# A change to a kernel

A Trainium2 kernel in raw Bass. Each change is traced through the code before it is run; then its result is given, and at the end why.

## The inputs

From the reference program:

~~~python
D_MODEL = 1024
BATCH = 1
SEQ = 512
DEPTH = 2
GRID_W = 64
CTX_LEN = 256
N_EVEN = (DEPTH + 1) // 2
N_ODD = DEPTH // 2
D_FF = 4 * D_MODEL
N_MOD = 6
EPS = 1e-6
ML_DK = 128
ML_DV = 128
ML_HEADS = D_MODEL // (2 * ML_DV)
ML_QK = ML_HEADS * ML_DK
ML_W = ML_HEADS * ML_DV
ML_CHUNK = 128
GATE_CAP = 15.0
AT_DH = 64
AT_HEADS = D_MODEL // (2 * AT_DH)
AT_KV_HEADS = AT_HEADS // 4
AT_GROUP = AT_HEADS // AT_KV_HEADS
AT_W = AT_HEADS * AT_DH
AT_KV_W = AT_KV_HEADS * AT_DH
WINDOW = 128
AT_BLOCK = 128
ROPE_BASE = 10000.0
EV_SIZES = (ML_QK, ML_QK, ML_W, ML_W, 4 * ML_HEADS, AT_W, AT_KV_W, AT_KV_W)
P_EVEN = 2 * ML_QK + 2 * ML_W + 4 * ML_HEADS + AT_W + 2 * AT_KV_W
MIX_W = ML_W + AT_W
RW_HEAD = 64
RW_HEADS = D_MODEL // RW_HEAD
RW_DECAY_LORA = 64
RW_AAA_LORA = 64
RW_GATE_LORA = 160
RW_LN_EPS = 64e-5
kernel_name = 'hybrid_mlstm_swa_rwkv7_dit_trunk'
~~~

The reference program's inputs, by name, type and shape:

~~~text
x: float32 [1, 512, 1024]
c: float32 [1, 1024]
ctx: float32 [1, 256, 1024]
c_ctx: float32 [1024]
ada_w: float32 [2, 1024, 6144]
ada_b: float32 [2, 6144]
norm1_g: float32 [2, 1024]
norm2_g: float32 [2, 1024]
mlp_w1: float32 [2, 1024, 4096]
mlp_w2: float32 [2, 4096, 1024]
ev_w_in: float32 [1, 1024, 2832]
ev_b_in: float32 [1, 2832]
ev_w_out: float32 [1, 1024, 1024]
ml_f_bias: float32 [1, 2, 4]
ml_out_g: float32 [1, 512]
at_q_g: float32 [1, 64]
at_k_g: float32 [1, 64]
at_sink: float32 [1, 8]
rw_mu: float32 [1, 6, 2, 1024]
rw_w_rkv: float32 [1, 3, 1024, 1024]
rw_w0: float32 [1, 2, 1024]
rw_w1: float32 [1, 2, 1024, 64]
rw_w2: float32 [1, 2, 64, 1024]
rw_a0: float32 [1, 2, 1024]
rw_a1: float32 [1, 2, 1024, 64]
rw_a2: float32 [1, 2, 64, 1024]
rw_g1: float32 [1, 1024, 160]
rw_g2: float32 [1, 160, 1024]
rw_k_k: float32 [1, 1024]
rw_k_a: float32 [1, 1024]
rw_r_k: float32 [1, 16, 64]
rw_ln_g: float32 [1, 1024]
rw_ln_b: float32 [1, 1024]
rw_w_out: float32 [1, 1024, 1024]
~~~

## The kernel

This version passes the check below. Parts that the changes do not touch are left out, as marked.

~~~python
from contextlib import ExitStack
import numpy as np
import concourse.bass as bass
from concourse import mybir
F32 = mybir.dt.float32
F32R = mybir.dt.float32r
U32 = mybir.dt.uint32
ALU = mybir.AluOpType
ACT = mybir.ActivationFunctionType
AX = mybir.AxisListType
P = 128
D = 1024
KT = D // P
LC = 256
LAT = 512
# ... lines 16 to 22 left out
SEGS = ((0, LC), (LC, LAT))
CTX, LATS = SEGS
N_IN = 23
T_IN = 0
T_OUT0 = T_IN + N_IN
T_MLP0 = T_OUT0 + 8
T_V = T_MLP0 + 64
# ... lines 30 to 33 left out
T_G = T_R + 8
T_OUT1 = T_G + 2
T_MLP1 = T_OUT1 + 8
NT = T_MLP1 + 64
# ... lines 38 to 43 left out
VOFF, NV = offsets([("c", 16), ("ada_b", 96), ("g1", 16), ("g2", 16), ("b_in", N_IN), ("fb", 1),
# ... lines 45 to 51 left out
def trunk(nc, zin, wall, ada, pv, cm, cm0, cm1, lora2, g2w, out, z_dram, vt_dram, vk_dram,
          y_dram, mod_dram):
    ctx = ExitStack()
    with ctx:
# ... lines 56 to 60 left out
        z = at("z", 0, [P, KT, T])
        WR = at("WR", 24, [P, 2, KT, P])
        WH = at("WH", 32, [P, 2, KT, P], F32R)
        WL = at("WL", 40, [P, 2, KT, P], F32R)
# ... lines 65 to 69 left out
        RA = 62
        RB = RA + 48
        XH = at("XH", RA, [P, KT, T], F32R)
        XL = at("XL", RA + 24, [P, KT, T], F32R)
        ps = ctx.enter_context(nc.psum_tensor("ps", [P, 8, 512], F32))
        SILU = at("SILU", 51.0625, [P, 16])
        SG = at("SG", 52.625, [P, 32])
        ADA = at("ADA", RB + 27, [P, 4, 2, KT, P])
# ... lines 78 to 83 left out
        Q = at("Q", RB, [P, N_IN, T])
        H = at("H", RB + 69, [P, 4, T])
        CM0 = at("CM0", RB + 81, [P, C0OFF["nsel"]])
        N5 = at("N5", RA, [64, 5, T])
        R5 = at("R5", RA + 15, [64, 5, T])
        BC = at("BC", RA + 30, [64, T])
        GM = at("GM", RA + 33, [64, T])
        IG = at("IG", RA + 36, [64, T])
        LF = at("LF", RA + 39, [64, T])
        GX = at("GX", RA + 42, [P, T])
        GF = at("GF", RA + 45, [64, T])
        MM = at("MM", 52.75, [64, 8])
        KVT = at("KVT", RA + 15, [P, 8, P])
        KVK = at("KVK", RA + 19, [P, 8, P])
        EE = at("EE", RA + 23, [P, 4, P])
        IW = at("IW", RA + 25, [P, 4, P])
        FL = at("FL", RA + 27, [P, 4, P])
        WM = at("WM", RA + 29, [P, 4, P])
        QT = at("QT", RA + 31, [P, 4, P])
        VW = at("VW", RA + 33, [P, 4, P + 1])
        YM = at("YM", RA + 35.25, [P, 4, P])
        CT = at("CT", RA + 37.25, [P, 2, 4, P + 1])
        NR = at("NR", RA + 41.5, [P, 4, P])
        CS = at("CS", RA + 43.5, [P, 6, 64])
        CW = at("CW", RA + 45, [P, 6, 64])
        def vec(name, j=0, n=1):
            return PV[:, VOFF[name] + j:VOFF[name] + j + n]
        def vecd(name, j):
            return PV[:, bass.ds(j + VOFF[name], 1)]
        def cmat(name, n=128):
            return CM[:, COFF[name]:COFF[name] + n]
        def c0(name, a, n):
            return CM0[:, C0OFF[name] + a:C0OFF[name] + a + n]
        def c1(name, a, n):
            return CM1[:, C1OFF[name] + a:C1OFF[name] + a + n]
        ident, ones, bd = cmat("ident"), cmat("ones"), cmat("bd")
        consts_in = sem("consts_in")
        cm0_in = sem("cm0_in")
        ada_in = [sem(f"ada_in{j}") for j in range(4)]
        silu = sem("silu")
        ada_done, ada_row, rowt_in, mod_t = (sem("ada_done"), sem("ada_row"), sem("rowt_in"),
                                             sem("mod_t"))
        mod_out = sem("mod_out")
        mod_ready = sem("mod_ready")
        w_in = [sem("w_in0"), sem("w_in1")]
        w_hi, w_lo, tile_done = sem("w_hi"), sem("w_lo"), sem("tile_done")
        acc_lat, acc_ctx = sem("acc_lat"), sem("acc_ctx")
        n_sq, n_acc, n_stat, n_std = sem("n_sq"), sem("n_acc"), sem("n_stat"), sem("n_std")
        n_tm, n_h = sem("n_tm"), sem("n_h")
        x_hi, x_lo = sem("x_hi"), sem("x_lo")
        hid_sq, hid_hi, hid_lo = sem("hid_sq"), sem("hid_hi"), sem("hid_lo")
        out_done = sem("out_done")
        waits_seen = sem("waits_seen")
# ... lines 137 to 145 stand in the diff
                    for j in range(2):
                        b = t0 + peel + j
                        body(i * 2 + b, i + b // 2, i * 2 + (peel + j), b % 2)
            else:
                pairs = 0
            for m in range(peel + 2 * pairs, n):
                body(t0 + m, (t0 + m) // 2, m, (t0 + m) % 2)
        def load_weights(sp):
            def body(t, half, m, s):
                sp.wait_ge(w_hi, t - 1)
                sp.wait_ge(w_lo, t - 1)
                sp.dma_start(WR[:, s], wall[bass.ds(t, 1)].rearrange("a p k m -> (a p) k m")
                             ).then_inc(w_in[s], 16)
            def until(a, b):
                tile_loop(sp, a, b - a, body)
            until(2, T_OUT0 + 4)
            until(T_OUT0 + 4, T_OUT1 + 4)
            scan_sync(sp)
            post_sync(sp)
            until(T_OUT1 + 4, NT)
        def split_hi(t, half, s, first=False):
            nc.scalar.wait_ge(w_in[s], (half + 1) * 16)
            nc.scalar.activation(WH[:, s], WR[:, s], ACT.Copy).then_inc(w_hi, 1)
        def split_lo(t, half, s):
            nc.vector.wait_ge(w_in[s], (half + 1) * 16)
# ... lines 171 to 180 stand in the diff
                    pe.wait_ge(acc_lat, t - 1)
                if CTX in segs:
# ... lines 183 to 199 stand in the diff
            def body(t, half, m, s):
                act.wait_ge(tile_done, t + 1)
                if evict is not None:
                    evict(t, m, s)
                if not isinstance(t, int) or t + 2 < NT:
                    split_hi(t + 2, half + 1, s)
            lim = max(0, min(n, NT - 2 - t0))
            tile_loop(act, t0, lim, body, peel)
            for m in range(lim, n):
                body(t0 + m, (t0 + m) // 2, m, (t0 + m) % 2)
        def step_dve(dve, t0, n, evict, peel=0):
            def body(t, half, m, s):
                dve.wait_ge(tile_done, t + 1)
                if evict is not None:
                    evict(t, m, s)
                if not isinstance(t, int) or t + 2 < NT:
                    split_lo(t + 2, half + 1, s)
            lim = max(0, min(n, NT - 2 - t0))
            tile_loop(dve, t0, lim, body, peel)
            for m in range(lim, n):
                body(t0 + m, (t0 + m) // 2, m, (t0 + m) % 2)
        def ada_sync(sp, lo, hi):
            def group(g, slot):
                sp.dma_start(ADA[:, slot], ada[bass.ds(g * 2, 2)].rearrange(
                    "a p k m -> p a k m")).then_inc(ada_in[slot], 16)
            if lo == 0:
                for j in range(4):
                    group(j, j)
                lo = 4
            with sp.Fori(lo // 4, hi // 4) as i:
                for j in range(4):
                    sp.wait_ge(ada_done, i * 4 + (j - 3))
                    group(i * 4 + j, j)
        def ada_pe(pe, lo, hi):
            def group(i, j):
                pe.wait_ge(ada_in[j], i * 16 + 16)
                if not (isinstance(i, int) and j < 2):
                    pe.wait_ge(ada_row, i * 4 + (j - 1))
                for k in range(KT):
                    mm = nc.tensor.matmul(ps[0:2, 4 + j % 2, 0:256], SILU[:, 2 * k:2 * k + 2],
                                          ADA[:, j, :, k], start=k == 0, stop=k == KT - 1)
                mm.then_inc(ada_done, 1)
            if lo == 0:
                pe.wait_ge(silu, 3)
                for j in range(4):
                    group(0, j)
                lo = 4
            with pe.Fori(lo // 4, hi // 4) as i:
                for j in range(4):
                    group(i, j)
        def silu_act(act):
            act.wait_ge(consts_in, 32)
# ... lines 252 to 293 left out
        def norm_pe(pe, n, segs):
            pe.wait_ge(n_acc, 8 * n + 8)
            for sg in segs:
                mm = nc.tensor.matmul(ps[:, 6 if sg is LATS else 7, 0:sg[1]], ones,
# ... lines 298 to 302 left out
        def norm_act(act, n, segs, z_wait, split):
# ... lines 304 to 309 left out
            for k in range(KT):
# ... lines 311 to 318 left out
            for sg in segs:
                nc.scalar.activation(B["STD"][:, sg[0]:sg[0] + sg[1]],
                                     ps[:, 6 if sg is LATS else 7, 0:sg[1]], ACT.Sqrt,
                                     bias=CO[:, 64:65], scale=1.0 / D).then_inc(n_std, 1)
            if split:
                for k in range(KT):
                    act.wait_ge(n_h, 8 * n + k + 1)
                    nc.scalar.activation(XH[:, k, a:T], B["HF"][:, k % 2, a:T], ACT.Copy
# ... lines 327 to 330 left out
        def norm_dve(dve, n, segs, z_wait, x0, split):
# ... lines 332 to 338 left out
            for k in range(KT):
# ... lines 340 to 348 left out
            dve.wait_ge(n_std, NSTD[n] + len(segs))
# ... lines 350 to 352 left out
            for k in range(KT):
# ... lines 354 to 358 left out
                if split and k >= 2:
                    dve.wait_ge(x_hi, x0 + k - 1)
                    dve.wait_ge(x_lo, x0 + k - 1)
                for i, sg in enumerate(segs):
                    v = SEGS.index(sg)
# ... lines 364 to 372 left out
                if split:
                    dve.wait_ge(n_h, 8 * n + k + 1)
                    dve.wait_ge(x_hi, x0 + k + 1)
                    nc.vector.tensor_tensor(XL[:, k, a:T], B["HF"][:, k % 2, a:T],
                                            XH[:, k, a:T].bitcast(F32), ALU.subtract
                                            ).then_inc(x_lo, 1)
        NSTD = {0: 0, 1: 2, 2: 4, 3: 6}
        U = at("U", RB, [P, KT, T + 6])
        def in_act(t, m, s):
            nc.scalar.activation(q_lat(m), acc(s, LATS), ACT.Identity,
# ... lines 383 to 386 left out
        def q_lat(m):
            return Q[:, bass.ds(m, 1), LC:T]
        def q_ctx(m):
            return Q[:, bass.ds(m, 1), 0:LC]
        def res_dve(layer, gate, segs):
            def evict(t, m, s):
                nc.vector.wait_ge(acc_lat, t)
                for sg in segs:
                    v = SEGS.index(sg)
                    zz = z[:, bass.ds(m, 1), sg[0]:sg[0] + sg[1]].rearrange("p a t -> p (a t)")
                    nc.vector.scalar_tensor_tensor(
                        out=zz, in0=acc(s, sg),
                        scalar=MOD[:, layer, bass.ds(m + 8 * gate, 1), v:v + 1].rearrange(
                            "p a b -> p (a b)"), in1=zz, op0=ALU.mult, op1=ALU.add
                        ).then_inc(acc_lat if sg is LATS else acc_ctx, 1)
            return evict
        HH = at("HH", RB, [P, KT, T], F32R)
        HL = at("HL", RB + 24, [P, KT, T], F32R)
        HR = at("HR", RB + 48, [P, 2, T])
        HS_ = at("HS_", RB + 54, [P, 2, T])
        def mlp(eng, which, layer, t0, segs, c0_, x_ready):
            a = 0 if CTX in segs else LC
            def up_act(hb):
                def evict(t, m, s):
                    n = m + hb
                    if not isinstance(n, int) or n >= 2:
                        nc.scalar.wait_ge(hid_sq, n - 1)
                    if CTX in segs:
                        nc.scalar.activation(HR[:, s, 0:LC], acc(s, CTX), ACT.Relu
                                             ).then_inc(acc_ctx, 1)
                    nc.scalar.activation(HR[:, s, LC:T], acc(s, LATS), ACT.Relu
                                         ).then_inc(acc_lat, 1)
                    nc.scalar.wait_ge(hid_sq, n + 1)
                    nc.scalar.activation(hh(HH, m), HS_[:, s, a:T], ACT.Copy
                                         ).then_inc(hid_hi, 1)
                return evict
            def up_dve(hb):
                def evict(t, m, s):
                    n = m + hb
                    nc.vector.wait_ge(acc_lat, t + 1)
                    if not isinstance(n, int) or n >= 2:
                        nc.vector.wait_ge(hid_hi, n - 1)
                        nc.vector.wait_ge(hid_lo, n - 1)
                    nc.vector.tensor_tensor(HS_[:, s, a:T], HR[:, s, a:T], HR[:, s, a:T],
                                            ALU.mult).then_inc(hid_sq, 1)
                    nc.vector.wait_ge(hid_hi, n + 1)
                    nc.vector.tensor_tensor(hh(HL, m), HS_[:, s, a:T], hh(HH, m).bitcast(F32),
                                            ALU.subtract).then_inc(hid_lo, 1)
                return evict
            def hh(x, m):
                return x[:, bass.ds(m, 1), a:T].rearrange("p a t -> p (a t)")
            for g in range(4):
                hb = 32 * layer + 8 * g + 2 * 0
# ... lines 440 to 446 stand in the diff
                    step_act(eng, tu, 8, up_act(hb), peel=2 if hb == 0 else 0)
                    step_act(eng, td, 8, None)
                else:
                    step_dve(eng, tu, 8, up_dve(hb), peel=2 if hb == 0 else 0)
                    step_dve(eng, td, 8, res_dve(layer, 5, segs))
        ml_gx, ml_gf, ml_sc, ml_g, ml_nat = (sem("ml_gx"), sem("ml_gf"), sem("ml_sc"),
                                             sem("ml_g"), sem("ml_nat"))
        ml_colp, ml_col = sem("ml_colp"), sem("ml_col")
        ml_kvt, ml_tr, ml_kvk = sem("ml_kvt"), sem("ml_tr"), sem("ml_kvk")
        ml_bc, ml_exp, ml_w, ml_vw = sem("ml_bc"), sem("ml_exp"), sem("ml_w"), sem("ml_vw")
        ml_num, ml_cn, ml_y, ml_ct, ml_nr = (sem("ml_num"), sem("ml_cn"), sem("ml_y"),
                                             sem("ml_ct"), sem("ml_nr"))
        ml_init = sem("ml_init")
        fin_o, fin_y, fin_hi = sem("fin_o"), sem("fin_y"), sem("fin_hi")
        fin_lo = sem("fin_lo")
        ORDER = [(0, 2, 1), (2, 6, 7)]
        def ml_gates_act(act):
            act.wait_ge(acc_lat, N_IN)
            act.wait_ge(acc_ctx, N_IN)
            act.wait_ge(ml_sc, 1)
            nc.scalar.activation(GX[:], Q[:, 16], ACT.Tanh, bias=CO[:, 67:68], scale=1.0 / CAP
                                 ).then_inc(ml_gx, 1)
            act.wait_ge(ml_gx, 1)
            act.wait_ge(cm0_in, 48)
            act.dma_start(GF[:], GX[64:128]).then_inc(ml_gf, 16)
            act.wait_ge(ml_gf, 16)
            nc.scalar.activation(GM[:], GF[:], ACT.Exp, scale=-CAP).then_inc(ml_gx, 1)
            act.wait_ge(ml_gx, 2)
            nc.scalar.activation(BC[:], GM[:], ACT.Ln, bias=CO[0:64, 66:67]).then_inc(ml_gx, 1)
            act.wait_ge(ml_colp, 12)
            pcol = ps[:, 6:8].rearrange("p a b -> p (a b)")
            nc.scalar.activation(CW[:], pcol[:, 384:768].rearrange("p (c r) -> p c r", c=6),
                                 ACT.Exp).then_inc(ml_col, 1)
            nc.scalar.activation(CS[:], pcol[:, 0:384].rearrange("p (c r) -> p c r", c=6),
                                 ACT.Copy).then_inc(ml_col, 1)
        def ml_gates_dve(dve):
            nc.vector.tensor_scalar(CO[:, 67:68], vec("fb"), 1.0 / CAP, None, ALU.mult
                                    ).then_inc(ml_sc, 1)
            dve.wait_ge(ml_gx, 3)
            nc.vector.tensor_scalar(IG[0:32], GX[0:32], CAP, None, ALU.mult).then_inc(ml_sc, 1)
            nc.vector.tensor_scalar(LF[0:32], BC[0:32], -1.0, None, ALU.mult).then_inc(ml_sc, 1)
            for sg in SEGS:
                a, b = sg[0], sg[0] + sg[1]
                nc.vector.tensor_scalar(IG[32:64, a:b], GX[32:64, a:b][:, ::-1], CAP, None,
                                        ALU.mult).then_inc(ml_sc, 1)
                nc.vector.tensor_scalar(LF[32:64, a:b], BC[32:64, a:b][:, ::-1], -1.0, None,
                                        ALU.mult).then_inc(ml_sc, 1)
            dve.wait_ge(ml_sc, 7)
            dve.wait_ge(cm0_in, 48)
            nc.vector.tensor_tensor_scan(BC[:], c0("reset", 0, T)[0:64], LF[:], 0.0, ALU.mult,
                                         ALU.add).then_inc(ml_g, 1)
            nc.vector.memset(MM[:, 0:1], 0.0).then_inc(ml_g, 1)
            dve.wait_ge(ml_g, 2)
# ... lines 500 to 520 left out
            for sg in SEGS:
# ... lines 522 to 537 left out
        def chunks(eng, body):
            for lo, hi, flip in ORDER:
                with eng.Fori(0, hi - lo) as i:
                    for d in range(2):
                        c = eng.snap(i + lo if d == 0 else i * -1 + (flip - lo))
                        body(i * 2 + (2 * lo + d), d, c, eng.snap(c * P))
        def ml_pe(pe):
            pe.wait_ge(ml_col, 2)
            pe.wait_ge(ml_init, 4)
            def body(u, d, c, off):
                tok = bass.ds(off, P)
                pe.wait_ge(ml_kvt, u + 1)
                pe.wait_ge(ml_ct, u * 4)
                for j in range(8):
                    mm = nc.tensor.transpose(ps[:, j // 4, P * (j % 4):P * (j % 4) + P],
                                             KVT[:, j], ident)
                mm.then_inc(ml_tr, 1)
                pe.wait_ge(ml_w, u)
                pe.wait_ge(ml_exp, u * 6)
                for h in range(4):
                    nc.tensor.matmul(ps[:, 5, P * h:P * h + P], KVT[:, h], Q[:, h, tok],
                                     start=True, stop=True)
                for r, bank in ((0, 2), (1, 3), (2, 4)):
                    for h in range(4):
                        o = ps[:, bank, P * h:P * h + P]
                        mm = nc.tensor.matmul(
                            o, c0("sel", P * (4 * d + h), P)[0:64], N5[:, r, tok], start=True,
                            stop=(r != 0))
                        if r == 0:
                            nc.tensor.matmul(o, ident, c0("neg", P * d, P), start=False,
                                             stop=True)
                mm.then_inc(ml_bc, 1)
                pe.wait_ge(ml_kvk, u + 1)
                pe.wait_ge(ml_vw, u + 1)
                pe.wait_ge(ml_y, u)
                for h in range(4):
                    o = ps[:, 6, P * h:P * h + P]
                    nc.tensor.matmul(o, KVK[:, 4 + h], WM[:, h], start=True, stop=False)
                    nc.tensor.matmul(o, CT[:, d, h, 0:P], QT[:, h], start=False, stop=True)
                nc.tensor.matmul(ps[:, 7, :], ones, WM[:].rearrange("p h t -> p (h t)"),
                                 start=True, stop=False)
                pe.wait_ge(ml_nr, u + 1)
                for h in range(4):
                    mm = nc.tensor.matmul(ps[:, 7, P * h:P * h + P], NR[:, h], QT[:, h],
                                          start=False, stop=(h == 3))
                mm.then_inc(ml_num, 1)
                for h in range(4):
                    mm = nc.tensor.matmul(ps[:, h // 2, (P + 1) * (h % 2):(P + 1) * (h % 2) + P + 1],
                                          KVK[:, h], VW[:, h], start=True, stop=True)
                mm.then_inc(ml_cn, 1)
# ... lines 588 to 590 left out
            def body(u, d, c, off):
                act.wait_ge(ml_num, u)
                nc.scalar.activation(KVT[:], Q[:, 4:12, bass.ds(off, P)], ACT.Copy
                                     ).then_inc(ml_kvt, 1)
                act.wait_ge(ml_tr, u + 1)
                act.wait_ge(ml_cn, u)
                nc.scalar.activation(KVK[:].rearrange("p j t -> p (j t)"),
                                     ps[:, 0:2].rearrange("p a b -> p (a b)"), ACT.Copy
                                     ).then_inc(ml_kvk, 1)
                act.wait_ge(ml_ct, u * 4)
                nc.scalar.activation(NR[:], CT[:, d, :, P:P + 1].broadcast_to([P, 4, P]),
                                     ACT.Copy).then_inc(ml_nr, 1)
                act.wait_ge(ml_bc, u + 1)
                act.wait_ge(ml_w, u)
                for h in range(4):
                    nc.scalar.activation(
                        EE[:, h], ps[:, 2, P * h:P * h + P], ACT.Exp,
                        bias=CS[:, bass.ds(c, 1), 32 * d + h:32 * d + h + 1].rearrange(
                            "p a b -> p (a b)")).then_inc(ml_exp, 1)
                nc.scalar.activation(IW[:].rearrange("p h t -> p (h t)"), ps[:, 3], ACT.Exp
                                     ).then_inc(ml_exp, 1)
                act.wait_ge(ml_y, u)
                nc.scalar.activation(FL[:].rearrange("p h t -> p (h t)"), ps[:, 4], ACT.Exp
                                     ).then_inc(ml_exp, 1)
# ... lines 615 to 619 left out
            def body(u, d, c, off):
                tok = bass.ds(off, P)
                dve.wait_ge(ml_exp, u * 6 + 4)
                dve.wait_ge(ml_num, u)
                dve.wait_ge(ml_cn, u)
                nc.vector.tensor_tensor(WM[:].rearrange("p h t -> p (h t)"),
                                        EE[:].rearrange("p h t -> p (h t)"), ps[:, 5],
                                        ALU.mult).then_inc(ml_w, 1)
                dve.wait_ge(ml_kvk, u + 1)
                ws = CW[:, bass.ds(c, 1), 32 * d:32 * d + 4].rearrange("p a (h b) -> p (a h) b",
                                                                      b=1)
                nc.vector.tensor_tensor(VW[:, :, 0:P], KVK[:, 4:8], ws.broadcast_to([P, 4, P]),
                                        ALU.mult)
                nc.vector.tensor_copy(VW[:, :, P:P + 1], ws)
                dve.wait_ge(ml_exp, u * 6 + 6)
                nc.vector.tensor_tensor(QT[:], Q[:, 0:4, tok], IW[:], ALU.mult
                                        ).then_inc(ml_vw, 1)
                dve.wait_ge(ml_cn, u + 1)
                dve.wait_ge(ml_nr, u + 1)
                last = P - 1 if d == 0 else 0
                for h in range(4):
                    o = (P + 1) * (h % 2)
                    nc.vector.scalar_tensor_tensor(
                        out=CT[:, d, h], in0=CT[:, d, h], scalar=IW[:, h, last:last + 1],
                        in1=ps[:, h // 2, o:o + P + 1], op0=ALU.mult, op1=ALU.add
                        ).then_inc(ml_ct, 1)
                fl = FL[:].rearrange("p h t -> p (h t)")
                nc.vector.tensor_tensor(fl, fl, ps[:, 7], ALU.max).then_inc(ml_g, 1)
                dve.wait_ge(ml_g, u * 4 + 30)
                nc.vector.scalar_tensor_tensor(out=fl, in0=ps[:, 7], scalar=-1.0, in1=fl,
                                               op0=ALU.mult, op1=ALU.max).then_inc(ml_g, 1)
                dve.wait_ge(ml_g, u * 4 + 31)
                nc.vector.reciprocal(YM[:], FL[:]).then_inc(ml_g, 1)
                dve.wait_ge(ml_g, u * 4 + 32)
                nc.vector.tensor_tensor(YM[:].rearrange("p h t -> p (h t)"), ps[:, 6],
                                        YM[:].rearrange("p h t -> p (h t)"), ALU.mult
                                        ).then_inc(ml_g, 1)
                dve.wait_ge(ml_g, u * 4 + 33)
                nc.vector.tensor_tensor(H[:, :, tok], H[:, :, tok], YM[:], ALU.add
                                        ).then_inc(ml_y, 1)
# ... lines 660 to 695 left out
        def hn_act(act):
# ... lines 697 to 707 left out
            for h in range(4):
                act.wait_ge(fin_y, h + 1)
                nc.scalar.activation(XH[:, h], FY[:, h % 2], ACT.Copy).then_inc(fin_hi, 1)
# ... lines 711 to 721 left out
        def hn_dve(dve):
# ... lines 723 to 747 left out
            def low(h):
                dve.wait_ge(fin_hi, h + 1)
                nc.vector.tensor_tensor(XL[:, h], FY[:, h % 2], XH[:, h].bitcast(F32),
# ... lines 751 to 787 left out
        KINDS = {"ctx": (0, 0, ()), "first": (2, 0, ((384, 1),)),
                 "mid": (3, -1, ((128, 0), (384, 1))), "last": (2, -1, ((256, 0),))}
        def blocks(eng, body):
            with eng.Fori(0, 2) as i:
                body(i, eng.snap(i * P), i, "ctx")
            body(2, LC, 2, "first")
            with eng.Fori(3, 5) as i:
                body(i, eng.snap(i * P), i, "mid")
# ... lines 796 to 863 left out
        def attn_act(act):
# ... lines 865 to 870 left out
            def body(b, tok, blk, kind):
                nb, rel, masks = KINDS[kind]
                n = P * (nb + 2)
                act.wait_ge(at_s, b * 8)
                for e in range(2):
                    nc.scalar.activation(
                        QZ[64 * e:64 * e + 64].rearrange("p (j e) t -> p j e t", e=2)[:, :, e],
                        Q[64 * e:64 * e + 64, QS0:QS0 + 4, bass.ds(tok, P)], ACT.Copy
                        ).then_inc(at_qz, 1)
                for h in range(9):
                    if h < 8:
                        s = h % 2
                        act.wait_ge(at_nb, b * 16 + (2 * h + 2))
                        if h >= 2:
                            act.wait_ge(at_t, b * 8 + (h - 1))
                        else:
                            act.wait_ge(at_t, b * 8)
                        src = ps[:, 2 * s:2 * s + 2].rearrange("p a b -> p (a b)")[
                            :, 512 - P * nb:512 + LC]
                        nc.scalar.activation(PP[:, s, 0:n], src, ACT.Exp,
                                             bias=SM[:, 1, h:h + 1], scale=SCALE,
                                             accum_out=SM[:, 2, h:h + 1]).then_inc(at_p, 1)
                    if h >= 1:
                        g = h - 1
                        act.wait_ge(at_t, b * 8 + (g + 1))
                        act.wait_ge(at_o, b * 8 + max(g - 1, 0))
                        nc.scalar.activation(PT[:, g % 2, 0:n],
                                             ps[:, 4:6].rearrange("p a b -> p (a b)")[:, 0:n],
                                             ACT.Copy).then_inc(at_pt, 1)
                act.wait_ge(at_r, b * 3 + 1)
                nc.scalar.activation(SM[:, 4], SM[:, 3], ACT.Exp).then_inc(at_es, 1)
                act.wait_ge(at_ot, b + 1)
                nc.scalar.activation(XH[:, 4:8, bass.ds(tok, P)],
                                     ps[:, 7].rearrange("p (j t) -> p j t", j=4), ACT.Copy
                                     ).then_inc(at_hi, 1)
            blocks(act, body)
        def attn_dve(dve):
# ... lines 908 to 913 left out
            def body(b, tok, blk, kind):
                nb, rel, masks = KINDS[kind]
                for h in range(8):
                    s = h % 2
                    dve.wait_ge(at_s, b * 8 + (h + 1))
                    src = ps[:, 2 * s:2 * s + 2].rearrange("p a b -> p (a b)")[
                        :, 512 - P * nb:512 + LC]
                    nc.vector.tensor_reduce(SM[:, 0, h:h + 1], src, AX.X, ALU.max
                                            ).then_inc(at_nb, 1)
                    dve.wait_ge(at_nb, b * 16 + (2 * h + 1))
                    nc.vector.tensor_scalar(SM[:, 1, h:h + 1], SM[:, 0, h:h + 1], -SCALE,
                                            SM[:, 5, h:h + 1], ALU.mult, ALU.min
                                            ).then_inc(at_nb, 1)
                dve.wait_ge(at_nb, b * 16 + 16)
                dve.wait_ge(at_es, b)
                nc.vector.tensor_tensor(SM[:, 3], SM[:, 1], vec("sink", 0, 8), ALU.add
                                        ).then_inc(at_r, 1)
                dve.wait_ge(at_es, b + 1)
                dve.wait_ge(at_p, b * 8 + 8)
                nc.vector.tensor_tensor(SM[:, 4], SM[:, 4], SM[:, 2], ALU.add).then_inc(at_r, 1)
                dve.wait_ge(at_r, b * 3 + 2)
                nc.vector.reciprocal(SM[:, 0], SM[:, 4]).then_inc(at_r, 1)
                dve.wait_ge(at_r, b * 3 + 3)
                dve.wait_ge(at_o, b * 8 + 8)
                dve.wait_ge(at_ot, b)
                nc.vector.tensor_tensor(ON[:], ps[:, 6].rearrange("p (h c) -> p h c", h=8),
                                        SM[:, 0][:, :, None].broadcast_to([P, 8, 64]), ALU.mult
                                        ).then_inc(at_on, 1)
                dve.wait_ge(at_ot, b + 1)
                dve.wait_ge(at_hi, b + 1)
                xs = bass.ds(tok, P)
                nc.vector.tensor_tensor(XL[:, 4:8, xs],
                                        ps[:, 7].rearrange("p (j t) -> p j t", j=4),
                                        XH[:, 4:8, xs].bitcast(F32), ALU.subtract
                                        ).then_inc(at_lo, 1)
# ... lines 949 to 955 left out
        RR = at("RR", RB + 24.5, [P, KT, LAT])
        KK_ = at("KK_", RB + 40.5, [P, KT, T])
# ... lines 958 to 965 left out
        MIXES = [(3, T_V, 8, SEGS), (2, T_K, 8, SEGS), (1, T_W, 1, SEGS), (4, T_A, 1, SEGS),
                 (0, T_R, 8, (LATS,)), (5, T_G, 2, (LATS,))]
        def ushift(k, sg, by):
            a = 2 + 2 * SEGS.index(sg) + sg[0] + by
            return U[:, k, a:a + sg[1]]
        def mix_act(act, q):
            i, t0, n, segs = MIXES[q]
            a = segs[0][0]
            def scale(k):
                if k >= 2:
                    act.wait_ge(x_lo, 16 + 8 * q + k - 1)
                for sg in segs:
# ... lines 978 to 983 left out
            act.wait_ge(x_lo, 16 + 8 * q)
            for k in range(KT):
                if k == 0:
                    scale(0)
                if k + 1 < KT:
                    scale(k + 1)
                act.wait_ge(mx_c, 8 * q + k + 1)
                nc.scalar.activation(XH[:, k, a:T], MX[:, k % 2, a:T], ACT.Copy).then_inc(x_hi, 1)
        def mix_dve(dve, q):
            i, t0, n, segs = MIXES[q]
            a = segs[0][0]
            for k in range(KT):
                dve.wait_ge(mx_a, 8 * q + k + 1)
                for by, sm in ((-1, mx_b), (1, mx_c)):
                    for sg in segs:
# ... lines 999 to 1005 left out
        def mix_pool(pool, q):
            a = MIXES[q][3][0][0]
            for k in range(KT):
                pool.wait_ge(x_hi, 16 + 8 * q + k + 1)
                nc.gpsimd.tensor_tensor(XL[:, k, a:T], MX[:, k % 2, a:T],
                                        XH[:, k, a:T].bitcast(F32), ALU.subtract
                                        ).then_inc(x_lo, 1)
        def at_tile(x, m, lo, hi):
            return x[:, bass.ds(m, 1), lo:hi].rearrange("p a t -> p (a t)")
        def mix_evict(q, eng):
            def act_side(t, m, s):
                if q <= 1:
                    nc.scalar.activation(at_tile(KK_, m, LC, T), acc(s, LATS), ACT.Copy
                                         ).then_inc(acc_lat, 1)
                elif q <= 3:
                    f = ACT.Tanh if q == 2 else ACT.Copy
                    nc.scalar.activation(H1[:, q - 2, 0:LC], acc(s, CTX), f).then_inc(acc_ctx, 1)
                    nc.scalar.activation(H1[:, q - 2, LC:T], acc(s, LATS), f).then_inc(acc_lat, 1)
                elif q == 4:
                    nc.scalar.activation(at_tile(RR, m, 0, LAT), acc(s, LATS), ACT.Copy
                                         ).then_inc(acc_lat, 1)
                else:
                    nc.scalar.activation(G1[:, m], acc(s, LATS), ACT.Tanh, scale=0.5
# ... lines 1029 to 1032 left out
            return act_side if eng == "act" else dve_side
# ... lines 1034 to 1064 left out
        KN = at("KN", RB, [P, KT, T])
# ... lines 1066 to 1071 left out
        def kk_pe(pe):
            pe.wait_ge(cm1_in, 16)
            for m in range(8):
                pe.wait_ge(kk_sq, m + 1)
                for b, sg in ((4, LATS), (5, CTX)):
# ... lines 1077 to 1082 left out
            for m in range(8):
                if m >= 2:
                    pe.wait_ge(kk_n, m - 1)
                for b, sg in ((0, LATS), (1, CTX)):
# ... lines 1087 to 1101 left out
        def kk_dve(dve):
# ... lines 1103 to 1111 left out
            for m in range(8):
                dve.wait_ge(kk_b, m + 1)
                for b, sg in ((0, LATS), (1, CTX)):
# ... lines 1115 to 1154 left out
        def turns(eng, body):
            body(0, "ctx", "ctx")
            with eng.Fori(1, CC - 1) as i:
# ... lines 1158 to 1160 left out
            with eng.Fori(CC + 1, CL - 1) as i:
                body(i, "lat", "lat")
            body(CL - 1, "lat", None)
        def chunk_at(eng, it, kind):
# ... lines 1165 to 1168 left out
            return [a, b] if isinstance(it, int) else [eng.snap(a), eng.snap(b)]
        def in_lat(eng, off):
            return off - LC if isinstance(off, int) else eng.snap(off + -LC)
# ... lines 1172 to 1360 left out
        def scan_dve(dve):
            dve.wait_ge(z_out, 16)
            dve.wait_ge(tile_done, T_G + 2)
# ... lines 1364 to 1536 left out
            def body(it, kind, nxt):
                off = chunk_at(sp, it, kind)
                if kind == "lat":
                    loff = [in_lat(sp, o) for o in off]
                for d in range(2):
                    if kind == "lat" and not (isinstance(it, int) and it == CC):
                        sp.wait_ge(cY, it * 2 + (d - 1 - 2 * CC))
                    elif not (isinstance(it, int) and it == 0):
                        sp.wait_ge(cS, it * 2 + (d - 1))
                    for e in range(2):
                        sp.dma_start(UV[d][ROWS[1 - e], :, e], vk[bass.ds(off[d], L), :, e]
                                     ).then_inc(vI[d], 16)
                if kind == "lat":
                    for d in range(2):
                        sp.wait_ge(yS, it * 2 + (d + 1 - 2 * CC))
                        sp.dma_start(y_dram[d][:, :, bass.ds(loff[d], L)], XX[d][:]
                                     ).then_inc(yO[d], 16)
            turns(sp, body)
        YC = at("YC", RB, [P, KT, LAT])
# ... lines 1556 to 1565 left out
                                   [sem("v_in0"), sem("v_in1")], sem("z_in"))
        po_s, po_m, po_c, po_q, po_v, po_d = (sem("po_s"), sem("po_m"), sem("po_c"),
                                              sem("po_q"), sem("po_v"), sem("po_d"))
        po_p, po_t, po_y, po_hi, po_lo = (sem("po_p"), sem("po_t"), sem("po_y"), sem("po_hi"),
                                          sem("po_lo"))
# ... lines 1571 to 1584 left out
        def post_pool(pool):
# ... lines 1586 to 1589 left out
            pool.wait_ge(po_lo, 8)
# ... lines 1591 to 1621 left out
        def post_act(act):
# ... lines 1623 to 1630 left out
            for m in range(8):
                act.wait_ge(po_y, m + 1)
                nc.scalar.activation(XH[:, m, LC:T], YT[:, m % 2], ACT.Copy).then_inc(po_hi, 1)
        def post_dve(dve):
# ... lines 1635 to 1646 left out
            for m in range(8):
                b = 4 * (m % 2)
                yt, yb = YT[:, m % 2], YB[:, m % 2]
                if m >= 2:
                    dve.wait_ge(po_hi, m - 1)
                    dve.wait_ge(po_lo, m - 1)
                dve.wait_ge(po_p, m + 1)
                dve.wait_ge(v_in[m % 2], 16 * (m // 2 + 1))
                nc.vector.scalar_tensor_tensor(out=yt, in0=YC[:, m], scalar=vec("ln_g", m),
                                               in1=ps[:, b], op0=ALU.mult, op1=ALU.mult
                                               ).then_inc(po_t, 1)
                nc.vector.tensor_tensor(yb, ps[:, b + 1], YV[:, m % 2], ALU.mult
                                        ).then_inc(po_t, 1)
                dve.wait_ge(po_t, 3 * m + 2)
                nc.vector.scalar_tensor_tensor(out=yt, in0=yt, scalar=vec("ln_b", m), in1=yb,
                                               op0=ALU.add, op1=ALU.add).then_inc(po_t, 1)
                dve.wait_ge(po_t, 3 * m + 3)
                nc.vector.tensor_tensor(yt, ps[:, b + 2], yt, ALU.mult).then_inc(po_y, 1)
                if m:
                    low_part(dve, m - 1)
            low_part(dve, 7)
        def low_part(dve, m):
            dve.wait_ge(po_hi, m + 1)
            nc.vector.tensor_tensor(XL[:, m, LC:T], YT[:, m % 2], XH[:, m, LC:T].bitcast(F32),
                                    ALU.subtract).then_inc(po_lo, 1)
        block = ctx.enter_context(nc.Block())
        @block.sync
        def _(sp):
            sp.dma_start(PV[:], pv).then_inc(consts_in, 16)
            sp.dma_start(CM[:], cm).then_inc(consts_in, 16)
            ada_sync(sp, 0, 8)
            sp.dma_start(z[:], zin).then_inc(consts_in, 16)
            for t in range(2):
                sp.dma_start(WR[:, t], wall[t]).then_inc(w_in[t % 2], 16)
            ada_sync(sp, 8, 48)
            load_weights(sp)
            sp.wait_ge(acc_lat, NT)
            sp.dma_start(out, z[:, :, LC:T]).then_inc(out_done, 16)
            sp.wait_ge(out_done, 16)
        @block.gpsimd
        def _(pool):
            pool.dma_start(NSEL[:], cm0[:, C0OFF["nsel"]:C0OFF["nbc"]]).then_inc(cm0_in, 16)
            pool.dma_start(NBC[:], cm0[0:16, C0OFF["nbc"]:NC0]).then_inc(cm0_in, 16)
            ada_pool(pool, 0)
            ada_pool(pool, 1)
            pool.dma_start(CM0[:], cm0[:, 0:C0OFF["nsel"]]).then_inc(cm0_in, 16)
            hn_pool(pool)
            attn_pool(pool)
            for q in range(6):
                mix_pool(pool, q)
                if q == 0:
                    vk_pool(pool)
            pool.wait_ge(x_lo, 64)
            pool.dma_start(HK[:], cm1[0:16, C1OFF["hbc"]:C1OFF["hbc"] + D]
                           ).then_inc(cm1_in, 16)
            scan_pool(pool)
            post_pool(pool)
        @block.tensor
        def _(pe):
            pe.wait_ge(consts_in, 32)
            ada_pe(pe, 0, 32)
# ... lines 1708 to 1714 stand in the diff
            attn_pe(pe)
# ... lines 1716 to 1725 stand in the diff
            scan_pe(pe)
# ... lines 1727 to 1733 stand in the diff
            with act.Fori(0, 12) as i:
                for s in range(2):
                    ada_act(act, 0, i * 2 + s, s)
            split_hi(0, 0, 0)
            split_hi(1, 0, 1)
            norm_act(act, 0, SEGS, [(consts_in, 48)], True)
            act.wait_ge(mod_out, 32)
            step_act(act, T_IN, N_IN, in_act)
            ml_gates_act(act)
            ml_act(act)
            hn_act(act)
            attn_act(act)
            step_act(act, T_OUT0, 8, None)
            norm_act(act, 1, SEGS, [(acc_lat, T_MLP0), (acc_ctx, T_MLP0)], True)
            mlp(act, "act", 0, T_MLP0, SEGS, T_MLP0, None)
            norm_act(act, 2, SEGS, [(acc_lat, T_V), (acc_ctx, T_V)], False)
            for q, (i, t0, n, segs) in enumerate(MIXES):
                if q == 1:
                    vk_act(act)
                mix_act(act, q)
                if q == 1:
                    act.wait_ge(vt_out, 16)
                    act.wait_ge(vk_t, 8)
                step_act(act, t0, n, mix_evict(q, "act"))
            kk_act(act)
            scan_act(act)
            post_act(act)
            step_act(act, T_OUT1, 8, None)
            norm_act(act, 3, (LATS,), [(acc_lat, T_MLP1)], True)
            mlp(act, "act", 1, T_MLP1, (LATS,), 0, None)
        @block.vector
        def _(dve):
            silu_dve(dve)
            split_lo(0, 0, 0)
            split_lo(1, 0, 1)
            norm_dve(dve, 0, SEGS, [(consts_in, 48)], 0, True)
            dve.wait_ge(mod_out, 32)
            step_dve(dve, T_IN, N_IN, in_dve)
            ml_gates_dve(dve)
            ml_dve(dve)
            hn_dve(dve)
            attn_dve(dve)
            step_dve(dve, T_OUT0, 8, res_dve(0, 2, SEGS))
            norm_dve(dve, 1, SEGS, [(acc_lat, T_MLP0), (acc_ctx, T_MLP0)], 8, True)
            mod_dve(dve, 1)
            mlp(dve, "dve", 0, T_MLP0, SEGS, T_MLP0, None)
            norm_dve(dve, 2, SEGS, [(acc_lat, T_V), (acc_ctx, T_V)], 16, False)
            mu = vec("mu", 0, 96).rearrange("p (i s k) -> p i s k", i=6, s=2)
            nc.vector.scalar_tensor_tensor(out=MC[:], in0=mu[:, :, 0], scalar=-1.0,
                                           in1=mu[:, :, 1], op0=ALU.mult, op1=ALU.subtract
                                           ).then_inc(mc_ready, 1)
            dve.wait_ge(mc_ready, 1)
            nc.vector.tensor_scalar(MC[:], MC[:], 1.0, None, ALU.add).then_inc(mc_ready, 1)
            for q, (i, t0, n, segs) in enumerate(MIXES):
# ... lines 1788 to 1791 left out
                step_dve(dve, t0, n, mix_evict(q, "dve"))
# ... lines 1793 to 1796 left out
            step_dve(dve, T_OUT1, 8, res_dve(1, 2, (LATS,)))
            norm_dve(dve, 3, (LATS,), [(acc_lat, T_MLP1)], 64, True)
            mlp(dve, "dve", 1, T_MLP1, (LATS,), 0, None)
def _tiles(w):
    return w.reshape(KT, P, -1, P).transpose(2, 1, 0, 3)
# ... lines 1802 to 1806 left out
def pack(a):
# ... lines 1808 to 1810 left out
    zin = zz.T.reshape(KT, P, T).transpose(1, 0, 2)
# ... lines 1812 to 1822 left out
    def mlp(layer):
        w1, w2 = _tiles(a["mlp_w1"][layer]), a["mlp_w2"][layer]
        return [x for g in range(4) for x in (w1[8 * g:8 * g + 8], _tiles(w2[D * g:D * g + D]))]
    g1 = np.concatenate([a["rw_g1"][0], np.zeros((D, 256 - 160), f)], 1)
    rkv = a["rw_w_rkv"][0]
    wall = np.concatenate(
        [_tiles(w_in), _tiles(a["ev_w_out"][0]), *mlp(0), _tiles(rkv[2]), _tiles(rkv[1]),
         _tiles(np.concatenate([a["rw_w1"][0, 0], a["rw_w1"][0, 1]], 1)),
         _tiles(np.concatenate([a["rw_a1"][0, 0], a["rw_a1"][0, 1]], 1)), _tiles(rkv[0]),
         _tiles(g1), _tiles(a["rw_w_out"][0]), *mlp(1)], 0)
    ada = np.concatenate([_tiles(a["ada_w"][0]), _tiles(a["ada_w"][1])], 0)
    cc = np.stack([a["c_ctx"], a["c"][0]], 0).reshape(2, KT, P).transpose(2, 1, 0).reshape(P, 16)
# ... lines 1835 to 1895 left out
SCRATCH = [("z_dram", (P, KT, LAT)), ("vt_dram", (P, KT, LAT)), ("vk_dram", (T, D)),
           ("y_dram", (2, P, KT, LAT)), ("mod_dram", (2, 2, 6 * D))]
def kernel(**inputs):
# ... lines 1899 to 1906 left out
    out = nc.dram_tensor("out_dram", (P, KT, LAT), F32, kind="ExternalOutput").ap()
# ... lines 1908 to 1911 left out
~~~

## The check

Each version is built for the chip and then run in the instruction-level simulator with its race detector on. The run must end, and the outputs must be finite and agree with the reference within bounds. A version can fail by a data race, a semaphore race, a deadlock, NaN or inf, wrong values, a read of memory that it has not written, or a refusal by the build. The simulator fills memory that was never written with NaN and refuses most reads of bytes that still belong to an earlier tile.

## Change 1, to the kernel above

~~~diff
--- before.py
+++ after.py
@@ -137,9 +137,10 @@
         X_COUNT = {"norm0": 0}
         def seg(x, s):
             return x[s[0]:s[0] + s[1]]
-        def tile_loop(eng, t0, n, body, peel=0):
+        def tile_loop(eng, t0, n, body, peel=0, skip=0):
             for m in range(min(peel, n)):
                 body(t0 + m, (t0 + m) // 2, m, (t0 + m) % 2)
+            peel = max(peel, skip)
             pairs = (n - peel) // 2
             if pairs > 1:
                 with eng.Fori(0, pairs) as i:
@@ -171,10 +172,8 @@
             nc.vector.wait_ge(w_hi, t + 1)
             nc.vector.tensor_tensor(WL[:, s], WR[:, s], WH[:, s].bitcast(F32),
                                     ALU.subtract).then_inc(w_lo, 1)
-        def gemm_pe(pe, t0, n, segs, c_before, xh, xl, x_wait=None, last_wait=None):
-            def body(t, half, m, s):
-                if x_wait is not None:
-                    pe.wait_ge(*x_wait)
+        def gemm_pe(pe, t0, n, segs, c_before, xh, xl, x_wait=None, last_wait=None, paced=None):
+            def ready(t, m):
                 pe.wait_ge(w_hi, t + 1)
                 pe.wait_ge(w_lo, t + 1)
                 if not isinstance(t, int) or t >= 2:
@@ -183,17 +182,35 @@
                     cc = c_before + m - 1
                     if not isinstance(cc, int) or cc >= 1:
                         pe.wait_ge(acc_ctx, cc)
+            def products(s, k):
+                for a, b, first in ((WH, xh, True), (WH, xl, False), (WL, xh, False)):
+                    for sg in segs:
+                        bank = 2 * s + (0 if sg is LATS else 1)
+                        mm = nc.tensor.matmul(
+                            ps[:, bank, 0:sg[1]], a[:, s, k], b[:, k, sg[0]:sg[0] + sg[1]],
+                            start=(k == 0 and first), stop=(k == KT - 1 and a is WL))
+                return mm
+            def body(t, half, m, s):
+                if x_wait is not None:
+                    pe.wait_ge(*x_wait)
+                ready(t, m)
                 for k in range(KT):
                     if k == KT - 1 and last_wait is not None:
                         pe.wait_ge(*last_wait)
-                    for a, b, first in ((WH, xh, True), (WH, xl, False), (WL, xh, False)):
-                        for sg in segs:
-                            bank = 2 * s + (0 if sg is LATS else 1)
-                            mm = nc.tensor.matmul(
-                                ps[:, bank, 0:sg[1]], a[:, s, k], b[:, k, sg[0]:sg[0] + sg[1]],
-                                start=(k == 0 and first), stop=(k == KT - 1 and a is WL))
+                    mm = products(s, k)
                 mm.then_inc(tile_done, 1)
-            tile_loop(pe, t0, n, body, peel=2 if t0 == 0 else 0)
+            side = 0
+            if paced is not None:
+                side = min(2, n)
+                for k in range(KT):
+                    pe.wait_ge(paced[0], paced[1] + k + 1)
+                    for j in range(side):
+                        if k == 0:
+                            ready(t0 + j, j)
+                        mm = products((t0 + j) % 2, k)
+                        if k == KT - 1:
+                            mm.then_inc(tile_done, 1)
+            tile_loop(pe, t0, n, body, skip=side)
         def acc(s, sg):
             return ps[:, 2 * s + (0 if sg is LATS else 1), 0:sg[1]]
         def step_act(act, t0, n, evict, peel=0):
@@ -440,7 +457,8 @@
                 tu, td = t0 + 16 * g, t0 + 16 * g + 8
                 cu = c0_ + 16 * g
                 if which == "pe":
-                    gemm_pe(eng, tu, 8, segs, cu, XH, XL, x_wait=x_ready)
+                    gemm_pe(eng, tu, 8, segs, cu, XH, XL,
+                            paced=x_ready if g == 0 else None)
                     gemm_pe(eng, td, 8, segs, cu + 8, HH, HL, x_wait=(hid_lo, hb + 7),
                             last_wait=(hid_lo, hb + 8))
                 elif which == "act":
@@ -1708,7 +1726,7 @@
             mod_pe(pe, 0)
             norm_pe(pe, 0, SEGS)
             ada_pe(pe, 32, 48)
-            gemm_pe(pe, T_IN, N_IN, SEGS, 0, XH, XL, x_wait=(x_lo, 8))
+            gemm_pe(pe, T_IN, N_IN, SEGS, 0, XH, XL, paced=(x_lo, 0))
             ml_gates_pe(pe)
             ml_pe(pe)
             hn_pe(pe)
@@ -1716,10 +1734,10 @@
             gemm_pe(pe, T_OUT0, 8, SEGS, T_OUT0, XH, XL, x_wait=(at_lo, 6))
             norm_pe(pe, 1, SEGS)
             mod_pe(pe, 1)
-            mlp(pe, "pe", 0, T_MLP0, SEGS, T_MLP0, (x_lo, 16))
+            mlp(pe, "pe", 0, T_MLP0, SEGS, T_MLP0, (x_lo, 8))
             norm_pe(pe, 2, SEGS)
             for q, (i, t0, n, segs) in enumerate(MIXES):
-                gemm_pe(pe, t0, n, segs, t0, XH, XL, x_wait=(x_lo, 24 + 8 * q))
+                gemm_pe(pe, t0, n, segs, t0, XH, XL, paced=(x_lo, 16 + 8 * q))
                 if q == 0:
                     vk_pe(pe)
             kk_pe(pe)
@@ -1727,7 +1745,7 @@
             post_pe(pe)
             gemm_pe(pe, T_OUT1, 8, (LATS,), 0, XH, XL, x_wait=(po_lo, 8))
             norm_pe(pe, 3, (LATS,))
-            mlp(pe, "pe", 1, T_MLP1, (LATS,), 0, (x_lo, 72))
+            mlp(pe, "pe", 1, T_MLP1, (LATS,), 0, (x_lo, 64))
         @block.scalar
         def _(act):
             silu_act(act)
~~~

### Trace

1. The diff, hunk by hunk.
 - `tile_loop` gains `skip`: peeled bodies run as before, then `peel = max(peel, skip)` moves the loop start.
 - `gemm_pe` gains `paced`. Its waits move into `ready(t, m)` (w_hi, w_lo, acc_lat, acc_ctx), and its matmuls into `products(s, k)` (banks 2s and 2s+1). A new front part computes up to two tiles together, k outermost, waiting on `paced[0]` per k. `peel=2 if t0 == 0` goes.
 - `mlp` on PE: the up product of g == 0 is paced; those of g = 1..3 have no x wait.
 - Calls: T_IN gets (x_lo, 0), mlp 0 (x_lo, 8), the mixes (x_lo, 16 + 8q), mlp 1 (x_lo, 64).

2. Loop coverage. Tile starts from the printed constants: T_IN 0, T_OUT0 23, T_MLP0 31, T_V 95. By the MIXES sizes the rest are K 103, W 111, A 112, R 113, G 121, OUT1 123, MLP1 131, with NT 195.
 - n = 23: the side part does m = 0, 1; peel becomes 2 and pairs = 10. The first loop trip gives t = 2 (half 1, s 0) and t = 3 (half 1, s 1). A middle trip, i = 5, gives t = 12, 13. The last, i = 9, gives t = 20, 21. The tail is m = 22, s = 0.
 - n = 8 at t0 = 31: side tiles 31 (s 1) and 32 (s 0). Pairs = 3, b = 33 and 34, so trips give 33..38, with `b % 2` being 1 then 0.
 - n = 2 (G): side 2, pairs 0, empty tail. n = 1 (W, A): side 1, pairs 0, `range(1, 1)` empty.
 - Unpaced calls have skip 0 and run as before. Every tile runs exactly once.

3. Did the lost `peel=2` at t0 = 0 matter? It kept t = 0, 1 out of the register loop, where `not isinstance(t, int)` makes the acc_lat wait unconditional. Tiles 0 and 1 now reach `ready` as Python ints: `t >= 2` is false for both, and cc = -1 and 0 fall to `cc >= 1`. The register loop begins at t = 2, waiting for acc_lat 1, which is tile 0's eviction.

4. Can tile t0+1's `ready` wait for something that needs tile t0 finished? That would deadlock, since t0 finishes only at k = 7.
 - It needs w_hi and w_lo at t0 + 2. Split t0+1 is issued by `split_hi(t + 2, ...)` in the step of tile t0 - 1, which precedes this norm or mix on ACT; DVE does the same. For T_IN, `split_hi(1, 0, 1)` and `split_lo(1, 0, 1)` come before norm 0.
 - It needs acc_lat t0: evictions of tiles 0..t0-1, all in the preceding phase. For t0 = 31 the pair asks 30 and 31, and norm 1 itself waits for `(acc_lat, T_MLP0)`, that is 31.
 - It needs acc_ctx c_before + 0, the earlier phases' total: 31 for mlp 0, 95 for V.
 None of the three comes from tile t0.

5. The x_lo counts. Norm 0 raises it 0 to 8 and norm 1 to 16; norm 2 is called with split False; mix q takes it from 16 + 8q to 24 + 8q, ending at 64; norm 3 goes to 72.
 - T_IN waits 1..8; mlp 0 waits 9..16; mix 0 waits 17..24; mix 5 waits 57..64; mlp 1 waits 65..72. Each final wait equals the old whole-phase value (8, 16, 24 + 8q, 72).
 - Might a different increment satisfy one? In norms only DVE increments, in k order. In mixes only Pool does, and its first needs x_hi 17, made by ACT after norm 2. Norm 3 follows the post phase. One engine at a time, phases ordered.

6. Does x_lo at base + k + 1 cover both operands of slice k? In the norm, DVE does `dve.wait_ge(x_hi, x0 + k + 1)` and then subtracts with `.then_inc(x_lo, 1)` into XL[:, k]. Pool does `pool.wait_ge(x_hi, 16 + 8 * q + k + 1)` before its subtract. So XH[:, k] from ACT is ordered through x_hi and XL[:, k] directly. `products` reads only `b[:, k, ...]`, and for LATS-only phases only columns LC onward, which is the written range a:T.

7. Now that PE reads while later slices are written, is there a WAR on XH or XL? Writers touch slices k+1 and up of the same pass, bytes PE has not yet been allowed to read. The next pass's ACT write of XH[:, 0] follows `act.wait_ge(tile_done, t + 1)` for every tile of the previous product, W's single tile included. Pool's XL write follows that through x_hi. Norms start after an acc_lat total. The overlap is therefore always on disjoint slices.

8. PSUM. The two interleaved groups use banks 2s and 2s+1 with different s, so four different banks. Each group's `start` occurs once per bank, at k == 0 with the first product, and `stop` at the last. The Trainium skill's PSUM page says a first matmul clears bits over its own whole bank only, so neither group wipes the other. Outputs are 512 and 256 fp32, within a bank.
 - Which other engine may touch banks 0..3 in the newly overlapped time? Norm statistics sit in 6 and 7, ada in 4 and 5.
 - `mod_dve(dve, 1)` runs after norm 1, and its banks are in left-out lines. The old product was released by x_lo 16, before `mod_dve` ran, and nothing in the old waits ordered tiles 31 and 32 (banks 2, 3, 0, 1) against it. The earlier start adds no new pairing there.

9. The q = 1 product follows `vk_pe` on PE, whose banks and readers are partly left out. Its first wait is now x_lo 25 instead of 32. x_lo 25 needs mx_a and x_hi from `mix_act(act, 1)`, which comes after `vk_act(act)` on ACT, so ACT's vk work is ahead of it in a FIFO queue. DVE lines 1788 to 1791 are left out; any vk reader placed there before the mix is likewise ahead of the mx_c that x_lo 25 needs. Order within them is not visible.
 `act.wait_ge(vt_out, 16)` and `vk_t` guard the eviction into KK_, not the product, and sit unchanged before `step_act`.

10. Do evictions start earlier over live norm or mix buffers (HR, HS_, KK_ or RR against HF or MX)? They start at tile_done, which is on the matmul at k == KT - 1, after the wait for base + 8. So all subtracts are complete, as before. tile_done rises for t0 and then t0+1, each on its own last matmul; the Trainium skill states that matmuls start and complete in program order, so the count t0 + 1 means tile t0.

11. Weight slots. Tile t0+2's split overwrites WH[s] only after tile_done t0 + 1, when tile t0 has consumed all eight k; slot 1 - s waits for tile t0+1. WR reload waits are unchanged.

12. Up products of g = 1..3 carry no x wait. PE already passed base + 8 in g = 0, and XH and XL are not rewritten until the next phase. The down products keep `(hid_lo, hb + 7)` and `last_wait`.

13. PE blocks inside the side part on x_lo k. Does a producer of x_lo need a later PE instruction? Norm statistics (`norm_pe`), `mod_pe` and `ada_pe(pe, 32, 48)` precede the product on PE, and `vk_pe` precedes q = 1. The visible producers use only ACT, DVE and Pool after that, so PE's wait cannot close a cycle.

14. Weighing. No fault was found in coverage, counts, slots or flags. Accumulation order within each bank is unchanged, so values should match. The riskiest new access is the read of XH[:, k] and XL[:, k] while later slices are written, closed by `pe.wait_ge(paced[0], paced[1] + k + 1)` together with the x_hi wait before each subtract. The remaining doubt is the unseen vk and mod lines. The forecast is a pass.

Verdict before the run: it passes the check (chance of passing: 88 in 100).

### Result

The version passed the check.

## Why change 1 passed

A near version failed with a data race:

~~~text
PsumBankConflict: PSUM bank conflict (core 0): DVE READ(ps) and the earlier PE WRITE(ps) both use PSUM bank 0, partitions 0-31, and nothing orders them: the earlier instruction is PE instruction #13698 and engine DVE is only synchronized with PE instructions through #13683.
Prior Instruction I-8282 :  PE Matmult out=[dt.float32@ps_set:[[4096, 128], [1, 512]]] in=[dt.float32r@XL_59_set+1024:[[6144, 128], [1, 512]], dt.float32r@WH_51_set+128:[[2048, 128], [1, 128]]] start_tensor_calc=False stop_tensor_calc=False tile_size=(128, 128) tile_position=(0, 0) 
[cut]
~~~

From that version to this one:

~~~diff
--- before.py
+++ after.py
@@ -1744,5 +1744,5 @@
             scan_pe(pe)
             post_pe(pe)
-            gemm_pe(pe, T_OUT1, 8, (LATS,), 0, XH, XL, paced=(po_lo, 0))
+            gemm_pe(pe, T_OUT1, 8, (LATS,), 0, XH, XL, x_wait=(po_lo, 8))
             norm_pe(pe, 3, (LATS,))
             mlp(pe, "pe", 1, T_MLP1, (LATS,), 0, (x_lo, 64))
~~~

The easiest place to break is the `T_OUT1` product. Its producer, `post_dve`, still reads PSUM while it makes XL: with `b = 4 * (m % 2)`, even m reads `ps[:, b]`, `ps[:, b + 1]` and `ps[:, b + 2]`, that is banks 0, 1 and 2. Tiles 123 and 124 of that product write banks 2 and 0.

This version keeps `x_wait=(po_lo, 8)`, taken in `body` before any matmul. The eighth `po_lo` comes from `low_part(dve, 7)`, behind every one of those reads.

The near version passed `paced=(po_lo, 0)`, so matmuls started after one slice. The message's PE write fits tile 124: bank 0, 512 columns, `WH_51_set+128` (slot 0, k = 1) and `XL_59_set+1024` (768 + 256, so k = 1 from column LC). It waited only for `po_lo` 2. The DVE read is likely `in1=ps[:, b]` of a later even m, probably 6; the message does not name it and `post_pe` is left out.

The phases that are paced differ. Norm statistics use banks 6 and 7, and the printed mix producers read MX and XH, not PSUM.

The deciding rule is in the message and on the PSUM page: two engines on one bank and quadrant must be ordered.

The trace in hindsight. The forecast was right. Step 8 decided it by asking which engine touches banks 0..3 during the earlier matmuls. It did not examine `post_dve`, a producer of XL that reads those banks, nor why `T_OUT1` stays unpaced. Step 14 ranked the slice reads of XH and XL as riskiest, whereas the near version broke on a PSUM bank.

Step 7 is false in "Norms start after an acc_lat total": norm 0 starts on `(consts_in, 48)`. Nothing reads XH before it, so the conclusion stands.

Steps 8, 9 and 13 rested partly on left-out `mod_dve`, vk and mix lines. The pass settles those doubts for the simulator's run and not for a chip.

To carry over. When a product is changed to start on its operand's first slices, check whether the producer of the later slices still reads PSUM banks that the product writes, as well as whether each slice is ready.
